# A change to a kernel

A Trainium2 kernel in raw Bass. Each change is traced through the code before it is run; then its result is given, and at the end why.

## The inputs

From the reference program:

~~~python
D_MODEL = 1024
BATCH = 1
SEQ = 256
DEPTH = 2
NORM_EPS = 1e-6
CONV_WIDTH = 4
DN_HEADS = 4
DN_HEAD_DIM = 128
DN_WIDTH = DN_HEADS * DN_HEAD_DIM
DN_CHUNK = 64
MB_HEADS = 4
MB_HEAD_DIM = 128
MB_WIDTH = MB_HEADS * MB_HEAD_DIM
MB_BLOCK = 256
MB_TOP_K = 3
MB_QUERY_BLOCK = 16
MB_SCALE = MB_HEAD_DIM ** -0.5
ROPE_THETA = 500000.0
ROPE_DIMS = MB_HEAD_DIM // 4
LRU_WIDTH = 512
LRU_GROUPS = 8
LRU_GROUP_DIM = LRU_WIDTH // LRU_GROUPS
LRU_C = 8.0
N_BRANCH = 3
FFN_HIDDEN = -(-8 * D_MODEL // (3 * 256)) * 256
IN_SPLIT_WIDTHS = (DN_WIDTH, DN_WIDTH, DN_WIDTH, DN_WIDTH, DN_HEADS, DN_HEADS,
                   MB_WIDTH, MB_WIDTH, MB_WIDTH, LRU_WIDTH, LRU_WIDTH, N_BRANCH * D_MODEL)
IN_COLS = sum(IN_SPLIT_WIDTHS)
kernel_name = 'hybrid_deltanet_moba_rglru_block'
~~~

The reference program's inputs, by name, type and shape:

~~~text
x: float32 [1, 256, 1024]
norm_mix: float32 [2, 1024]
w_in: float32 [2, 1024, 7688]
b_gate: float32 [2, 3072]
dn_conv: float32 [2, 4, 1536]
dn_a_log: float32 [2, 4]
dn_dt_bias: float32 [2, 4]
dn_norm: float32 [2, 128]
dn_out: float32 [2, 512, 1024]
mb_out: float32 [2, 512, 1024]
lru_conv_w: float32 [2, 4, 512]
lru_conv_b: float32 [2, 512]
lru_w_r: float32 [2, 8, 64, 64]
lru_b_r: float32 [2, 512]
lru_w_i: float32 [2, 8, 64, 64]
lru_b_i: float32 [2, 512]
lru_lambda: float32 [2, 512]
lru_out: float32 [2, 512, 1024]
w_o: float32 [2, 1024, 1024]
norm_ffn: float32 [2, 1024]
ffn_in: float32 [2, 1024, 5632]
ffn_down: float32 [2, 2816, 1024]
norm_final: float32 [1024]
~~~

## The kernel

This version passes the check below. Parts that the changes do not touch are left out, as marked.

~~~python
from contextlib import ExitStack
import numpy as np
import concourse.bass as bass
from concourse import mybir
F32 = mybir.dt.float32
F32R = mybir.dt.float32r
I32 = mybir.dt.int32
ALU = mybir.AluOpType
ACT = mybir.ActivationFunctionType
AX = mybir.AxisListType.X
P = 128
D = 1024
T = 256
L = 2
# ... lines 15 to 20 left out
KT = D // P
HALF = 1024
C_IN = 30
C_Y = 6
C_WO = 4
PAIRS = FFN // 256
C_FFN = 3 * PAIRS
CH = C_IN + C_Y + C_WO + C_FFN
NH = 2 * CH
FFN0 = C_IN + C_Y + C_WO
RING = 5
AHEAD = RING - 1
ROOT = -27.0 / 1024
MV0 = 26
CONVS, LX = (2, 3, 4, 5, 0, 1), (12, 13)
AT = {2: 4, 6: 6, 3: 8, 7: 10, 4: 12, 8: 14, 5: 16, 9: 18, 0: 20, 14: 22, 1: 24, 12: 30, 13: 32, 15: 34}
GATE0 = 36
FM = sorted(AT, key=AT.get)
CHUNK = {AT[c] // 2: c for c in FM}
TQ, TK, TV, TMQ, TMK, TMV, TLX, TLY, TZ, TG = 0, 4, 8, 12, 16, 20, 24, 28, 32, 36
NT = 60
OFF = {}
def _place(names):
    at = 0
    for name, n in names:
        OFF[name] = at
        at += n
    return at
NPAR = _place([("conv", 16 * TAPS), ("convb", 4), ("br", 4), ("bi", 4), ("lam", 4),
               ("dnorm", 1), ("alog", 4), ("dtb", 4), ("wr", 512), ("wi", 512)])
CON = {}
_at = 0
for _n, _k in [("causal", 128), ("fold", 8), ("cos", 256), ("sin", 256), ("tri", 128), ("eye", 64),
               ("up1", 64), ("up2", 64), ("up4", 64), ("up8", 64), ("up16", 64), ("up32", 64)]:
    CON[_n] = _at
    _at += _k
NCON = _at
class Signal:
    def __init__(self, sem, name, known):
        self.sem, self.name = sem, name
        self.marks = known.get(name, {})
        self.n, self.new, self.layer = 0, {}, -1
    def up(self, step=None, layer=None):
        self.n += 1
        if step is not None:
            self.mark(step, layer)
        return self.sem, 1
    def mark(self, step, layer=None):
        self.new[self.layer if layer is None else layer, step] = self.n
    def at(self, layer, step):
# ... lines 71 to 77 stand in the diff
            return ctx.enter_context(nc.sbuf_tensor(name, shape, dt))
        def sem(name):
            return ctx.enter_context(nc.semaphore(name))
        raw = sb("raw", [P, RING, HALF])
        whi = sb("whi", [P, RING, HALF], F32R)
        wlo = sb("wlo", [P, RING, HALF], F32R)
        x = sb("x", [P, 2, D])
        ahi = sb("ahi", [P, KT, T], F32R)
        alo = sb("alo", [P, KT, T], F32R)
        proj = sb("proj", [P, NT, T])
        bhi = sb("bhi", [P, 12, T], F32R)
        blo = sb("blo", [P, 12, T], F32R)
        con = sb("con", [P, NCON])
        ident = sb("ident", [P, P])
        par = sb("par", [P, NPAR])
        nrm = sb("nrm", [P, 2 * L * KT])
        tmp = sb("tmp", [P, 2, 2 * T])
        tmq = sb("tmq", [P, 2 * T])
        Tm = sb("Tm", [P, 8, SUB])
        Rm = sb("Rm", [P, 8, SUB])
        Rs = sb("Rs", [P, 4, SUB])
        inv = sb("inv", [P, 8, P])
        attnT = sb("attnT", [P, 8, P])
        Vb = sb("Vb", [P, 8, HD])
        Kend = sb("Kend", [P, HEADS, HD])
        small = sb("small", [P, 312])
        wab = sb("wab", [P, KT, 16], F32R)
        rab = sb("rab", [P, L, KT, 8])
        bank = [ctx.enter_context(nc.psum_tensor(f"bank{i}", [P, 512], F32)) for i in range(8)]
        loaded_raw = [sem(f"loaded_raw{i}") for i in range(RING)]
        loaded_x = [sem(f"loaded_x{i}") for i in range(2)]
        loaded_final, loaded_ident = sem("loaded_final"), sem("loaded_ident")
        loaded_gb = [sem(f"loaded_gb{i}") for i in range(2)]
        loaded_con, loaded_nrm, loaded_par, loaded_ab = (sem(n) for n in ("loaded_con", "loaded_nrm", "loaded_par", "loaded_ab"))
# ... lines 112 to 117 stand in the diff
        PE = Signal(sem("tensor_done"), "pe", known)
        DV = Signal(sem("vector_done"), "dv", known)
        AC = Signal(sem("scalar_done"), "ac", known)
        PO = Signal(sem("gpsimd_done"), "po", known)
        signals = (PE, DV, AC, PO)
        block = ctx.enter_context(nc.Block())
        def c_(name, n=None, p=slice(0, P)):
            return con[p, CON[name]:CON[name] + n]
        def p_(name, i=0, n=1, p=slice(0, P)):
            return par[p, OFF[name] + i:OFF[name] + i + n]
        sm = {}
        at = 0
        for name, n in [("gcol", 8), ("bcol", 8), ("egc", 8), ("gneg", 8), ("mx", 8), ("rs", 8),
                        ("brh", 4), ("bih", 4), ("sp2", 4), ("sp4n", 4), ("nwh", 1), ("anex", 4), ("hr", 2), ("s2r", 2),
                        ("s4", 4), ("wn", 2), ("un", 2), ("v", 12), ("vabs", 12), ("e", 12), ("s", 12), ("s2", 12), ("acc", 12),
                        ("g", 8), ("ss", 2), ("nr", 2), ("ssk", 8), ("ssq", 8), ("sso", 8), ("kw", 8), ("kb", 8), ("kr", 8), ("sq", 3), ("rt", 1),
                        ("vsc", 8), ("qe", 8), ("ro", 8), ("n0", 16), ("n1", 16)]:
            sm[name] = small[:, at:at + n]
            at += n
        assert at <= 312
        def tiles(t, n, p=slice(0, P)):
            return proj[p, t:t + n, :]
        def flat(ap):
            return ap.rearrange("p a b -> p (a b)")
        def mat(t):
            return flat(tiles(t, 2)).rearrange("p (g c) -> p g c", g=8)
        def wide(t, n):
            return flat(tiles(t, n)).rearrange("p (g c) -> p g c", c=P)
        def over(ap, n):
            return ap.unsqueeze(1).broadcast_to([ap.shape[0], n, ap.shape[1]])
        def each(ap, n):
            return ap.unsqueeze(2).broadcast_to([ap.shape[0], ap.shape[1], n])
        ROT, AB, E1, NC, N01, CM, XM = 48, 44, 36, 40, 42, 44, 46
        SQJ, XS = 52, 36
        PR, PT, VTOK = 48, 54, 8
        VB32, VT, QB32, QT = 20, 56, 24, 44
        S1, WB, VN0, VN1, O1, OJ, OZ, ZT = 36, 16, 18, 38, 20, 24, 4, 4
        XC, TR, TI, A0, UU, HS = 12, 8, 0, 24, 20, 12
        MIX32, MIXT = 36, 44
        MIX, GB = 0, (16, 18)
        JUNK, FINAL, XW = 44, TZ, 8
        lower, upper = slice(0, 64), slice(64, 128)
        halves = ((0, lower), (1, upper))
        other = (upper, lower)
        quads = (slice(0, 4), slice(4, 8))
        def b3(i, g):
            return bank[i][:, :].rearrange("p (g c) -> p g c", g=g)
        def ffn_half(f):
            if f < 4:
                return "gu", 0, f
# ... lines 168 to 208 left out
        def gu_bank(j, t):
            return bank[(2 * j - 2 + t) % 3 if j else 4 + t]
        def in_bank(c):
            return bank[FM.index(c) % 2]
        def in_copied(c):
            if c in CONVS:
                return DV, ("conv", CONVS.index(c))
            if c in LX:
                return DV, ("xc", LX.index(c))
            return AC, ("in", c)
        def by_transfer(j):
            return 1 <= j < PAIRS - 1
        def hid_turned(j):
            return flat(tiles(HID + 2 * (j % 2), 2)) if by_transfer(j) else bank[3][:, :]
        def hid_count(l, j):
            return l * (PAIRS - 2) + j
        def xt_of(kt, t):
            return bank[6 + kt // 4][:, (kt % 4) * P:(kt % 4 + 1) * P] if t else bank[kt // 2][:, (kt % 2) * P:(kt % 2 + 1) * P]
        def landed(m):
            return loaded_raw[m % RING], 16 * (m // RING + 1)
        @block.sync
        def _(sp):
            def load(m):
                if m >= RING:
                    sp.wait_ge(*DV.at("w", ("lo", m - RING)))
                sp.dma_start(raw_of(m), wstream[m // 2, :, (m % 2) * HALF:(m % 2 + 1) * HALF]).then_inc(loaded_raw[m % RING], 16)
            sp.dma_start(x[:, 0, :], x_in[:, 0, :]).then_inc(loaded_x[0], 16)
            load(0)
            sp.dma_start(x[:, 1, :], x_in[:, 1, :]).then_inc(loaded_x[1], 16)
            load(1)
            sp.wait_ge(loaded_x[0], 16)
            load(2)
            sp.wait_ge(loaded_raw[0], 16)
            load(3)
            sp.dma_start(rab[:, :, :, :], ab_in).then_inc(loaded_ab, 16)
            sp.wait_ge(loaded_x[1], 16)
            sp.dma_start(con[:, :], consts).then_inc(loaded_con, 16)
            load(4)
            for l in range(L):
                if l:
                    sp.wait_ge(*DV.at(l - 1, ("mixed", 3)))
                sp.dma_start(par[:, :], params[l]).then_inc(loaded_par, 16)
                for k in range(NH):
                    j, r = divmod(k - 2 * FFN0 - 6, 6)
                    if r == 0 and by_transfer(j):
                        for t in range(2):
                            sp.wait_ge(*DV.at(l, ("hid32", j, t)))
                            for a in range(4):
                                sp.dma_start(turned[j % 2, :, :, t * P + 32 * a:t * P + 32 * a + 32].rearrange("b c r -> c b r"),
                                             proj[32 * a:32 * a + 32, TH + 2 * (j % 2) + t, :].rearrange("c (b r) -> c b r", r=32)).then_inc(written_hid, 16)
                    if r == 1 and by_transfer(j):
# ... lines 260 to 265 stand in the diff
                            sp.dma_start(vturn.rearrange("b c (g q) -> c g b q", q=P)[:, :, :, 32 * a:32 * a + 32],
                                         flat(tiles(VB32, 4, slice(32 * a, 32 * a + 32))).rearrange("c (g b k) -> c g b k", g=8, b=4)
                                         ).then_inc(written_v, 16)
                    if k == 27:
                        sp.wait_ge(written_v, 64 * (l + 1))
                        sp.dma_start(flat(tiles(VT, 4)), vturn.rearrange("b c n -> (b c) n")).then_inc(loaded_v, 16)
                    if k == 36:
                        sp.wait_ge(*DV.at(l, "q32"))
                        for a in range(4):
                            sp.dma_start(qturn.rearrange("b c (g q) -> c g b q", q=P)[:, :, :, 32 * a:32 * a + 32],
                                         flat(tiles(QB32, 4, slice(32 * a, 32 * a + 32))).rearrange("c (g b k) -> c g b k", g=8, b=4)
                                         ).then_inc(written_q, 16)
                    if k == 38:
                        sp.wait_ge(written_q, 64 * (l + 1))
                        sp.dma_start(flat(tiles(QT, 4)), qturn.rearrange("b c n -> (b c) n")).then_inc(loaded_q, 16)
                    if k == 40:
                        sp.wait_ge(*DV.at(l, "probs32"))
                        for a in range(4):
                            sp.dma_start(probs.rearrange("b c (g q) -> c g b q", q=P)[:, :, :, 32 * a:32 * a + 32],
                                         flat(tiles(PT, 6, slice(32 * a, 32 * a + 32))).rearrange("c (g b k) -> c g b k", g=12, b=4)
                                         ).then_inc(written_probs, 16)
                    if k == 41:
                        sp.wait_ge(written_probs, 64 * (l + 1))
                        sp.dma_start(flat(tiles(PR, 6)), probs.rearrange("b c n -> (b c) n")).then_inc(loaded_probs, 16)
                    if k == 70:
                        for t in range(2):
                            sp.wait_ge(*DV.at(l, ("mix32", t)))
                            for a in range(4):
                                sp.dma_start(mixture[:, :, t * P + 32 * a:t * P + 32 * a + 32].rearrange("b c r -> c b r"),
                                             flat(tiles(MIX32 + 2 * t, 2, slice(32 * a, 32 * a + 32))).rearrange("c (b r) -> c b r", r=32)).then_inc(written_mix, 16)
                        sp.wait_ge(written_mix, 128 * (l + 1))
                        sp.dma_start(tiles(MIXT, 4), mixture.rearrange("(f b) c t -> (b c) f t", f=4)).then_inc(loaded_mix, 16)
                    if l * NH + k + RING < NM:
                        load(l * NH + k + RING)
                    for e in range(6):
                        if k == (GATE0 + 5, GATE0 + 2)[e] if e < 2 else k == GATE0 + 4 * e + 1:
                            sp.wait_ge(*(DV.at(l, ("gate", e - 2, 1)) if e > 1 else PE.at(l, "o0" if e else ("vn", 1))))
                            sp.dma_start(flat(tiles(GB[e % 2], 2)), gbias[l, e]).then_inc(loaded_gb[e % 2], 16)
                    if l == L - 1 and k == 2 * FFN0:
                        sp.wait_ge(*DV.at(l, ("mixed", 3)))
                        sp.dma_start(flat(tiles(FINAL, 4)), final).then_inc(loaded_final, 16)
            sp.wait_ge(*AC.at(L, ("out", 0)))
            sp.wait_ge(*DV.at(L, ("out", 0)))
            sp.dma_start(out[:, 0, :], x[:, 0, :]).then_inc(stored, 16)
            sp.wait_ge(*DV.at(L, ("out", 1)))
            sp.dma_start(out[:, 1, 512:D], x[:, 1, 512:D]).then_inc(stored, 16)
            sp.wait_ge(stored, 48)
        @block.tensor
        def _(pe):
            def products(dst, wcol, m, hi, lo, first, last):
                pe.matmul(dst, whi_of(m)[:, wcol], hi, start=first, stop=False, skip_group_check=True)
# ... lines 317 to 542 left out
                    if q == 0 and t == 0:
                        pe.wait_ge(*AC.at(l, "kend"))
                    ins = token_half(l, k, q, t, bank[6 + t][:, :])
                    if q == 3:
                        ins.then_inc(*PE.up(("mv", t)))
                if q < 3:
                    ins.then_inc(*PE.up(("bulk", k)))
                else:
                    PE.mark(("bulk", k))
            def gate_tokens(l, k):
                e, q = divmod(k - GATE0, 4)
                for t in range(2):
                    if q == 0:
                        if e > 1:
                            pe.wait_ge(*DV.at(l, ("gate", e - 2, t)))
                        elif e == 1:
                            pe.wait_ge(*(AC.at(l, ("vn", 1)) if t else DV.at(l, "o1")))
                        else:
                            pe.wait_ge(*(AC.at(l, ("in", 15)) if t else DV.at(l, ("xc", 1))))
                    ins = token_half(l, k, q, t, gate_bank(e, t)[:, :])
                    if q == 3:
                        ins.then_inc(*PE.up(("gate", e, t)))
                if q < 3:
                    ins.then_inc(*PE.up(("bulk", k)))
                else:
                    PE.mark(("bulk", k))
            def turn_mixed(l, hf):
                for t in range(2):
                    pe.wait_ge(*DV.at(l, ("mixf", hf, t)))
                    for f in range(4):
                        ins = pe.transpose(mix_turned(hf, f // 2)[:, (f % 2) * T + t * P:(f % 2) * T + (t + 1) * P],
                                           mix_tiles(t, hf)[:, f * P:(f + 1) * P], ident[:, :])
                ins.then_inc(*PE.up(("mixT", hf)))
            def exact(dst, lhsT, rhs, start=True, stop=True):
                return pe.matmul(dst, lhsT, rhs, start=start, stop=stop, skip_group_check=True)
            def turn(b, j, src):
                return pe.transpose(b3(b + j // 4, 4)[:, j % 4, :], src, ident[:, :])
            def side(l, k):
                if k == 3:
                    pe.wait_ge(*DV.at(l, "wab"))
                    for kt in range(KT):
                        pe.matmul(bank[3][0:16, 0:T], wab[:, kt, :], ahi[:, kt, :], start=kt == 0, stop=False, skip_group_check=True)
                        ins = pe.matmul(bank[3][0:8, 0:T], wab[:, kt, 0:8], alo[:, kt, :], start=False, stop=kt == KT - 1, skip_group_check=True)
                    ins.then_inc(*PE.up("ab"))
                if k == 4:
                    pe.wait_ge(loaded_con, 16)
                    pe.wait_ge(*DV.at(l, "abrows"))
                    for m in range(2):
                        ins = exact(bank[3][:, T + 8 * m:T + 8 * m + 8], proj[0:16, AB, m * P:(m + 1) * P], c_("fold", 8, slice(0, 16)))
                    ins.then_inc(*PE.up("abT"))
# ... lines 593 to 604 stand in the diff
                        h, m = divmod(g, 2)
# ... lines 606 to 612 stand in the diff
                        ins = exact(b3(4 + g // 4, 4)[:, g % 4, :], tok, tok)
                    ins.then_inc(*PE.up("kk"))
                if k == 29:
                    pe.wait_ge(*DV.at(l, ("silu", 5)))
                    for g in range(8):
                        h, m = divmod(g, 2)
                        tok = slice(m * P, (m + 1) * P)
                        ins = exact(b3(2 + g // 4, 4)[:, g % 4, :], proj[:, TK + h, tok], proj[:, TQ + h, tok])
                    ins.then_inc(*PE.up("qk"))
                if 19 <= k <= 28:
                    i, part = divmod(k - 19, 2)
                    if part == 0:
                        pe.wait_ge(*DV.at(l, ("level", i)))
                        for g in range(4):
                            for a, pa in halves:
                                exact(b3(4, 8)[pa, g, :], mat(CM)[pa, g, :], Tm[pa, g, :])
                            for a, pa in halves:
                                ins = exact(b3(5, 8)[other[a], 4 + g, :], mat(CM)[pa, 4 + g, :], Tm[pa, 4 + g, :])
                        ins.then_inc(*PE.up(("X", i)))
                    else:
                        pe.wait_ge(*AC.at(l, ("xcopy", i)))
                        for g in range(4):
                            for a, pa in halves:
                                exact(b3(4, 8)[pa, g, :], mat(XM)[pa, g, :], Rm[pa, g, :])
                            for a, pa in halves:
                                ins = exact(b3(5, 8)[pa, 4 + g, :], mat(XM)[other[a], 4 + g, :], Rs[other[a], g, :])
                        ins.then_inc(*PE.up(("RX", i)))
                if k == 29:
                    pe.wait_ge(*DV.at(l, "blocks"))
                    for g in range(4):
                        exact(b3(4, 8)[upper, g, :], mat(N01)[lower, g, :], Tm[lower, g, :])
                        ins = exact(b3(4, 8)[lower, 4 + g, :], mat(N01)[lower, 4 + g, :], Tm[lower, 4 + g, :])
                    ins.then_inc(*PE.up("XN"))
                if k == 30:
                    pe.wait_ge(*AC.at(l, "xn"))
                    for g in range(4):
                        exact(b3(5, 8)[lower, g, :], mat(XM)[upper, g, :], inv[upper, g, SUB:P])
                        ins = exact(b3(4, 8)[lower, 4 + g, :], mat(XM)[lower, 4 + g, :], Rs[lower, g, :])
                    ins.then_inc(*PE.up("corner"))
                if k == 31:
                    pe.wait_ge(*DV.at(l, "attn"))
                    pe.wait_ge(*DV.at(l, ("rope", 1)))
                    pe.wait_ge(*AC.at(l, "vb"))
                    pe.wait_ge(*AC.at(l, ("mv", 1)))
                    for h in range(HEADS):
                        exact(b3(6, 4)[:, h, :], proj[:, TMQ + h, 0:P], proj[:, TMK + h, 0:P])
                        ins = exact(bank[2 + h // 2][:, (h % 2) * T:(h % 2 + 1) * T], proj[:, TMQ + h, P:T], proj[:, TMK + h, :])
                    ins.then_inc(*PE.up("scores"))
                if k == 42:
                    pe.wait_ge(loaded_probs, 16 * (l + 1))
                    pe.wait_ge(*AC.at(l, "tanh_i"))
                    vt, pt = wide(VTOK, 4), wide(PR, 6)
# ... lines 665 to 671 left out
                if k == 31:
                    pe.wait_ge(*DV.at(l, "inverse"))
                    for h in range(HEADS):
                        ins = exact(b3(7, 4)[:, h, :], inv[:, 2 * h, :], Vb[:, 2 * h, :])
                    ins.then_inc(*PE.up(("vn", 0)))
                if k == 32:
                    pe.wait_ge(*AC.at(l, ("vn", 0)))
                    for h in range(HEADS):
                        ins = exact(b3(5, 4)[:, h, :], Kend[:, h, :], wide(VN0, 2)[:, h, :])
                    ins.then_inc(*PE.up("state"))
                    for h in range(HEADS):
                        ins = exact(b3(4, 4)[:, h, :], attnT[:, 2 * h, :], wide(VN0, 2)[:, h, :])
                    ins.then_inc(*PE.up("o0"))
                if k == 34:
                    pe.wait_ge(*AC.at(l, "state"))
                    pe.wait_ge(*DV.at(l, "masked"))
                    for h in range(HEADS):
                        ins = exact(b3(7, 4)[:, h, :], proj[:, TK + h, P:T], wide(S1, 2)[:, h, :])
                    ins.then_inc(*PE.up("ks"))
                if k == 35:
                    for h in range(HEADS):
                        ins = exact(b3(6, 4)[:, h, :], proj[:, TQ + h, P:T], wide(S1, 2)[:, h, :])
                    ins.then_inc(*PE.up("qs"))
                if k == 36:
                    pe.wait_ge(*DV.at(l, "w"))
                    for h in range(HEADS):
                        ins = exact(b3(7, 4)[:, h, :], inv[:, 2 * h + 1, :], wide(WB, 2)[:, h, :])
                    ins.then_inc(*PE.up(("vn", 1)))
                if k == 37:
                    pe.wait_ge(*AC.at(l, ("vn", 1)))
                    for h in range(HEADS):
                        ins = exact(b3(5, 4)[:, h, :], attnT[:, 2 * h + 1, :], wide(VN1, 2)[:, h, :])
# ... lines 704 to 718 left out
                if k == 43:
                    pe.wait_ge(*DV.at(l, "gated"))
                    for h in range(HEADS):
                        for m in range(2):
                            ins = turn(4, 2 * h + m, wide(OZ, 4)[:, 4 * m + h, :])
# ... lines 724 to 728 left out
            for l in range(L):
# ... lines 730 to 732 left out
                for k in range(NH):
# ... lines 734 to 786 left out
                    else:
                        f = k - 2 * FFN0
                        kind, j, q = ffn_half(f)
                        if kind == "gu" and j == 0:
                            if q % 2:
                                gate_up_first(l, k, q, lambda: x_transpose(l, "ffn", 1))
                        elif kind == "gu":
# ... lines 794 to 803 left out
        def _(act):
# ... lines 805 to 844 left out
                hi(l * NH + 3)
                x_scaled(l, 0)
                for c in range(2):
                    x_round(l, "mix", 2 * l, 0, (4, 5) if c else range(4))
                    act.wait_ge(*DV.at(l, ("mix", "x", 1, c)))
                    square(l, 1, c)
                x_round(l, "mix", 2 * l, 0, (6, 7))
                x_scaled(l, 1)
                x_round(l, "mix", 2 * l, 1, range(KT))
            def ffn_norm(l):
                for t in range(2):
                    x_round(l, "ffn", 2 * l + 1, t, range(KT))
                for t in range(2):
                    squares("ffn", t)
            def wab_hi(l):
                if l == 0:
                    act.wait_ge(loaded_ab, 16)
                act.copy(wab[:, :, 0:8], rab[:, l, :, :]).then_inc(*AC.up("wabh"))
            def squares(step, t):
                act.activation(flat(tiles(JUNK + 4 * t, 4)), x[:, t, :], ACT.Square,
                               accum_out=sm["ss"][:, t:t + 1]).then_inc(*AC.up((step, "sq", t)))
            def taps(l, k):
                if k in CONV_AT:
                    c = CONV_AT.index(k)
                    act.wait_ge(*PE.at(l, ("bulk", k - 1)))
                    if c >= 2:
                        act.wait_ge(*DV.at(l, ("silu", c - 2)))
                    for i in range(2):
                        act.activation(tmp[:, c % 2, i * T:(i + 1) * T], in_bank(CONVS[c])[:, i * T:(i + 1) * T], ACT.Copy,
                                       scale=p_("conv", TAPS * (2 * CONVS[c] + i) + 3)).then_inc(*AC.up(("tap", c)))
                if k in (AT[12] + 2, AT[13] + 2):
                    c = CHUNK[k // 2 - 1]
                    act.wait_ge(*PE.at(l, ("bulk", k - 1)))
                    if c == 12:
                        act.wait_ge(*PE.at(l, "scores"))
                    for i in range(2):
                        t = 2 * (c - 12) + i
                        act.activation(proj[:, XC + t, :], in_bank(c)[:, i * T:(i + 1) * T], ACT.Identity, bias=p_("convb", t),
                                       scale=p_("conv", TAPS * (12 + t) + 3)).then_inc(*AC.up(("xtap", c - 12)))
            def side(l, k):
                if k == 0:
                    wab_hi(l)
                if k == 3:
                    act.wait_ge(loaded_par, l * 16 + 16)
                    act.activation(sm["anex"], p_("alog", 0, 4), ACT.Exp).then_inc(*AC.up("anex"))
                if k == 5:
                    act.wait_ge(*DV.at(l, "aabs"))
                    act.activation(sm["e"], sm["vabs"], ACT.Exp, scale=-1.0).then_inc(*AC.up())
                    act.activation(sm["bcol"], sm["bcol"], ACT.Tanh, scale=0.5).then_inc(*AC.up("aexp"))
                if k - 1 in CONV_AT:
# ... lines 895 to 906 stand in the diff
                    act.wait_ge(*PE.at(l, "kT"))
                    for g in range(8):
                        act.activation(wide(SQJ, 4)[:, g, :], b3(6 + g // 4, 4)[:, g % 4, :], ACT.Square,
                                       accum_out=sm["ssk"][:, g:g + 1]).then_inc(*AC.up())
                    AC.mark("ssk")
                if k == 39:
                    act.wait_ge(loaded_q, 16 * (l + 1))
                    for g in range(8):
                        act.activation(wide(QT, 4)[:, g, :], wide(QT, 4)[:, g, :], ACT.Square,
                                       accum_out=sm["ssq"][:, g:g + 1]).then_inc(*AC.up())
                    AC.mark("ssq")
                if k == 16:
                    act.wait_ge(*DV.at(l, "kb"))
                    act.wait_ge(*AC.at(l, "decays"))
                    for g in range(8):
                        act.activation(wide(E1, 4)[:, g, :], wide(E1, 4)[:, g, :], ACT.Copy, scale=sm["kb"][:, g:g + 1]).then_inc(*AC.up("decay"))
                    act.wait_ge(*AC.at(l, "decay"))
                    for h in range(HEADS):
                        act.activation(Kend[:, h, :], b3(6 + h // 2, 4)[:, 2 * h % 4, :], ACT.Copy, scale=wide(E1, 4)[:, 2 * h, P - 1:P]).then_inc(*AC.up("kend"))
                if 20 <= k <= 29 and k % 2 == 0:
                    act.wait_ge(*DV.at(l, ("level", (k - 20) // 2)))
                    for a, pa in halves:
                        act.copy(Rs[other[a], :, :], Rm[pa, 4:8, :]).then_inc(*AC.up())
                    act.wait_ge(*PE.at(l, ("X", (k - 20) // 2)))
                    for b, gs in enumerate(quads):
                        act.copy(mat(XM)[:, gs, :], b3(4 + b, 8)[:, gs, :]).then_inc(*AC.up(("xcopy", (k - 20) // 2)))
                if k == 30:
                    act.wait_ge(*DV.at(l, "blocks"))
                    act.copy(Rs[lower, :, :], inv[upper, 4:8, SUB:P]).then_inc(*AC.up())
                    act.wait_ge(*PE.at(l, "XN"))
                    for pa, gs in ((upper, quads[0]), (lower, quads[1])):
                        act.copy(mat(XM)[pa, gs, :], b3(4, 8)[pa, gs, :]).then_inc(*AC.up("xn"))
                if k == 33:
                    act.wait_ge(*PE.at(l, "state"))
                    act.copy(flat(tiles(S1, 2)), bank[5][:, :]).then_inc(*AC.up("state"))
                if k == 29:
                    act.wait_ge(loaded_v, 16 * (l + 1))
                    act.wait_ge(*DV.at(l, "vsc"))
                    for g in range(8):
                        act.activation(Vb[:, g, :], wide(VT, 4)[:, g, :], ACT.Copy, scale=sm["vsc"][:, g:g + 1]).then_inc(*AC.up("vb"))
                if k in (AT[6] + 2, AT[7] + 2, AT[8] + 2, AT[9] + 2, AT[14] + 2, AT[15] + 2):
                    c = CHUNK[k // 2 - 1]
                    act.wait_ge(*PE.at(l, ("bulk", k - 1)))
                    if c < 10:
                        for i in range(2):
                            rows = slice(32 * (2 * (c % 2) + i), 32 * (2 * (c % 2) + i) + 32)
                            act.copy(proj[rows, ROT + 2 * (c // 8), :], in_bank(c)[rows, i * T:(i + 1) * T]).then_inc(*AC.up(("rows", c)))
                    act.copy(flat(tiles(2 * c, 2)), in_bank(c)[:, :]).then_inc(*AC.up(("in", c)))
                if k == MV0 + 4:
                    for t in range(2):
                        act.wait_ge(*PE.at(l, ("mv", t)))
                        act.copy(flat(tiles(VTOK + 2 * t, 2)), bank[6 + t][:, :]).then_inc(*AC.up(("mv", t)))
                if k == 33:
                    act.wait_ge(*DV.at(l, "rowmax"))
                    pr = flat(tiles(PR, 6))
                    for g in range(8):
                        a, b = (g * P, g * P + P) if g < 4 else (512 + (g - 4) * T, 512 + (g - 3) * T)
                        act.activation(pr[:, a:b], pr[:, a:b], ACT.Exp, bias=sm["mx"][:, g:g + 1], scale=HD ** -0.5,
# ... lines 965 to 981 left out
                if k in (41, 46):
                    w, dst, bias = ("wi", TI, "bih") if k == 41 else ("wr", TR, "brh")
                    act.wait_ge(*PE.at(l, w))
                    for t in range(2):
                        act.activation(proj[:, dst + t, :], bank[2][:, t * T:(t + 1) * T], ACT.Tanh,
                                       bias=sm[bias][:, t:t + 1], scale=0.5).then_inc(*AC.up())
                    for t in range(2, 4):
                        for a, pa in halves:
                            act.activation(proj[pa, dst + t, :], bank[3][other[a], (t - 2) * T:(t - 1) * T], ACT.Tanh,
                                           bias=sm[bias][pa, t:t + 1], scale=0.5).then_inc(*AC.up())
                    AC.mark("tanh_i" if k == 41 else "tanh_r")
                if k == 39:
                    for m in range(2):
                        if m:
                            act.wait_ge(*DV.at(l, "o1"))
                        for h in range(HEADS):
                            act.activation(wide(OJ, 4)[:, 4 * m + h, :], wide(O1, 2)[:, h, :] if m else b3(4, 4)[:, h, :], ACT.Square,
                                           accum_out=sm["sso"][:, 2 * h + m:2 * h + m + 1]).then_inc(*AC.up())
                    AC.mark("osq")
                if k == 47:
                    act.wait_ge(*AC.last())
                    for t in range(4):
                        act.activation(proj[:, A0 + t, :], proj[:, TR + t, :], ACT.Exp,
                                       bias=sm["sp4n"][:, t:t + 1], scale=sm["sp4n"][:, t:t + 1]).then_inc(*AC.up())
                if k == 48:
                    act.wait_ge(*AC.last())
                    for t in range(4):
                        act.activation(proj[:, TR + t, :], proj[:, TR + t, :], ACT.Tanh,
                                       bias=sm["sp2"][:, t:t + 1], scale=sm["sp2"][:, t:t + 1]).then_inc(*AC.up())
# ... lines 1011 to 1082 left out
            act.dma_start(nrm[:, :], norms).then_inc(loaded_nrm, 16)
            act.dma_start(ident[:, :], ident_in).then_inc(loaded_ident, 16)
# ... lines 1085 to 1101 left out
            for t, pieces in ((0, PIECES[3:]), (1, PIECES[:3])):
# ... lines 1103 to 1108 left out
                act.activation(sm["rt"], sm["sq"][:, i:i + 1], ACT.Sqrt, bias=sm["un"][:, t:t + 1], scale=MEAN).then_inc(*AC.up(("root", t)))
# ... lines 1110 to 1115 left out
        def _(dv):
# ... lines 1117 to 1250 left out
            def last_update():
# ... lines 1252 to 1282 left out
                step(dv.tensor_scalar(tiles(FINAL, 4), tiles(FINAL, 4), ROOT, None, ALU.mult), "final")
# ... lines 1284 to 1303 left out
            def side(l, k):
# ... lines 1305 to 1338 left out
                if k == 11:
                    dv.wait_ge(*PE.at(l, "gcum"))
                    step(dv.tensor_copy(sm["gcol"], bank[3][:, 0:8]))
                    step(dv.tensor_scalar(sm["gneg"], bank[3][:, 0:8], -1.0, None, ALU.mult), "gcol")
# ... lines 1343 to 1352 left out
                if k == 5:
                    for t in range(2):
                        dv.wait_ge(*AC.at(l, ("tz", t)))
                        step(dv.scalar_tensor_tensor(out=flat(tiles(TZ + 2 * t, 2)), in0=flat(tiles(ZT + 2 * t, 2)), scalar=1.0,
                                                     in1=bank[4 + t][:, :], op0=ALU.add, op1=ALU.mult), ("zs", t))
# ... lines 1358 to 1369 left out
                if k == 17:
                    dv.wait_ge(*PE.at(l, "kk"))
                    dv.wait_ge(*AC.at(l, "decay"))
                    for b in range(2):
                        gs = slice(4 * b, 4 * b + 4)
                        for a, pa in halves:
                            cs = slice(SUB * a, SUB * a + SUB)
                            step(dv.tensor_tensor(mat(NC)[pa, gs, :], b3(4 + b, 4)[pa, :, cs], wide(E1, 4)[pa, gs, cs], ALU.mult))
                    for b in range(2):
                        gs = slice(4 * b, 4 * b + 4)
                        step(dv.tensor_tensor(mat(N01)[lower, gs, :], b3(4 + b, 4)[lower, :, SUB:P], wide(E1, 4)[lower, gs, SUB:P], ALU.mult), "n01")
# ... lines 1381 to 1394 left out
                if k == 30:
                    dv.wait_ge(*PE.at(l, "qk"))
                    for b in range(2):
                        gs = slice(4 * b, 4 * b + 4)
                        step(dv.tensor_tensor(attnT[:, gs, :], b3(2 + b, 4), wide(E1, 4)[:, gs, :], ALU.mult), "attn")
                if 20 <= k <= 29:
# ... lines 1401 to 1405 left out
                    elif i < 4:
                        dv.wait_ge(*PE.at(l, ("RX", i)))
                        for b, gs in enumerate(quads):
                            step(dv.tensor_tensor(Rm[:, gs, :], Rm[:, gs, :], b3(4 + b, 8)[:, gs, :], ALU.subtract))
                        settle()
                        step(dv.transpose(flat(Tm[:, :, :]), flat(Rm[:, :, :])), ("level", i + 1))
                    else:
                        dv.wait_ge(*PE.at(l, ("RX", i)))
                        for a, pa in halves:
                            for b, gs in enumerate(quads):
                                step(dv.tensor_tensor(inv[pa, gs, SUB * a:SUB * a + SUB], Rm[pa, gs, :], b3(4 + b, 8)[pa, gs, :], ALU.subtract))
# ... lines 1417 to 1422 left out
                if k == 31:
                    dv.wait_ge(*PE.at(l, "corner"))
                    for b, gs in enumerate(quads):
                        step(dv.tensor_scalar(inv[lower, gs, SUB:P], b3(5 - b, 8)[lower, gs, :], -1.0, None, ALU.mult), "inverse")
                if k == 35:
# ... lines 1428 to 1430 left out
                    for h in range(HEADS):
                        step(dv.scalar_tensor_tensor(out=wide(WB, 2)[:, h, :], in0=b3(7, 4)[:, h, :], scalar=sm["n1"][:, h:h + 1],
                                                     in1=Vb[:, 2 * h + 1, :], op0=ALU.mult, op1=ALU.add), "w")
                if k == 38:
                    dv.wait_ge(*PE.at(l, "qs"))
                    for h in range(HEADS):
                        step(dv.tensor_scalar(wide(O1, 2)[:, h, :], b3(6, 4)[:, h, :], sm["egc"][:, 2 * h + 1:2 * h + 2], None, ALU.mult))
# ... lines 1438 to 1440 left out
                if k == 36:
                    dv.wait_ge(*DV.at(l, "probs"))
# ... lines 1443 to 1449 left out
                if k == 41:
                    settle()
                    for m in range(2):
                        for h in range(HEADS):
                            step(dv.scalar_tensor_tensor(out=wide(OZ, 4)[:, 4 * m + h, :], in0=wide(O1, 2)[:, h, :] if m else b3(4, 4)[:, h, :],
                                                         scalar=sm["ro"][:, 2 * h + m:2 * h + m + 1], in1=wide(TZ, 4)[:, 4 * m + h, :],
# ... lines 1456 to 1478 left out
                if k == 32:
# ... lines 1480 to 1482 left out
                    step(dv.tensor_tensor(p0, b3(6, 4), over(c_("causal", 128), 4), ALU.add))
# ... lines 1484 to 1496 left out
                if k == 34:
# ... lines 1498 to 1504 left out
                    step(dv.tensor_tensor(p1, p1, each(sm["rs"][:, 4:8], T), ALU.mult), "probs")
# ... lines 1506 to 1634 left out
            step(dv.tensor_scalar(mixw, mixw, ROOT, None, ALU.mult), "norms")
# ... lines 1636 to 1656 left out
        def _(po):
            for l in range(L):
                PO.layer = l
                po.wait_ge(*AC.at(l, "dif"))
                po.affine_select(wide(E1, 4), wide(E1, 4), [[0, 8], [1, P]], ALU.is_ge, -1e4, base=0, channel_multiplier=-1).then_inc(*PO.up("causal"))
# ... lines 1662 to 1686 left out
def kernel(x, norm_mix, w_in, b_gate, dn_conv, dn_a_log, dn_dt_bias, dn_norm, dn_out, mb_out,
# ... lines 1688 to 1691 left out
    A = np.asarray
    win = A(w_in)
    turned = win.copy()
    for base in (2056, 2568):
        for h in range(HEADS):
            head = win[:, :, base + P * h:base + P * h + P]
            turned[:, :, base + P * h:base + P * h + P] = np.roll(head, 32 * h, axis=2)
    stream = np.zeros((L * CH, P, 2 * HALF), np.float32)
    wi = _columns(turned).reshape(L, KT, P, C_IN, 256).transpose(0, 3, 2, 1, 4).reshape(L, C_IN, P, 2 * HALF)
# ... lines 1701 to 1704 left out
    wo = A(w_o).reshape(L, C_WO, 2, P, D).transpose(0, 1, 3, 2, 4).reshape(L, C_WO, P, 2 * HALF)
    fi = A(ffn_in).reshape(L, 2, 4, P, 2, PAIRS, 256).transpose(0, 5, 1, 3, 2, 4, 6).reshape(L, PAIRS, 2, P, 2 * HALF)
    fd = A(ffn_down).reshape(L, PAIRS, 2, P, D).transpose(0, 1, 3, 2, 4).reshape(L, PAIRS, P, 2 * HALF)
    for l in range(L):
        s = stream[l * CH:(l + 1) * CH]
        s[0:2], s[MV0 // 2:MV0 // 2 + 2] = z[l], mv[l]
        for c in FM:
            s[AT[c] // 2] = wi[l][c]
        s[GATE0 // 2:C_IN] = gates[l]
        s[C_IN:C_IN + C_Y] = ys[l]
        s[C_IN + C_Y:FFN0] = wo[l]
        s[FFN0:FFN0 + 2] = fi[l, 0]
        for j in range(1, PAIRS):
            s[FFN0 + 3 * j - 1:FFN0 + 3 * j + 1], s[FFN0 + 3 * j + 1] = fi[l, j], fd[l, j - 1]
        s[CH - 1] = fd[l, PAIRS - 1]
    par = np.zeros((L, P, NPAR), np.float32)
    def put(name, a):
        par[:, :a.shape[1], OFF[name]:OFF[name] + a.shape[2]] = a
    def tiled(a, n):
        return A(a).reshape(L, n, P).transpose(0, 2, 1)
    cw = np.concatenate([A(dn_conv), A(lru_conv_w)], 2).reshape(L, TAPS, 16, P)
    put("conv", cw.transpose(0, 3, 2, 1).reshape(L, P, 64))
    put("convb", tiled(lru_conv_b, 4))
    put("br", tiled(lru_b_r, 4))
    put("bi", tiled(lru_b_i, 4))
    put("lam", tiled(lru_lambda, 4))
    put("dnorm", A(dn_norm).reshape(L, P, 1))
    put("alog", np.broadcast_to(A(dn_a_log).reshape(L, 1, 4), (L, P, 4)))
    put("dtb", np.broadcast_to(A(dn_dt_bias).reshape(L, 1, 4), (L, P, 4)))
    for name, w in (("wr", A(lru_w_r)), ("wi", A(lru_w_i))):
        w = w.reshape(L, 4, 2, 64, 64)
        for t in range(4):
            for g in range(2):
                par[:, 64 * g:64 * g + 64, OFF[name] + P * t + 64 * g:OFF[name] + P * t + 64 * g + 64] = w[:, t, g]
    nm, nf = tiled(norm_mix, KT), tiled(norm_ffn, KT)
    norms = np.concatenate([w[l] for l in range(L) for w in (nm, nf)], 1)
    gbias = np.ascontiguousarray(np.broadcast_to(A(b_gate).reshape(L, 6, 1, 512), (L, 6, P, 512)))
    final = np.broadcast_to(A(norm_final)[None, :], (P, D))
    ab = win[:, :, 2048:2056].reshape(L, KT, P, 8).transpose(2, 0, 1, 3)
    xs = A(x).reshape(2, P, D).transpose(1, 0, 2)
    arrays = {"stream_dram": stream, "params_dram": par, "gbias_dram": gbias, "consts_dram": _constants(),
              "norms_dram": np.ascontiguousarray(norms), "final_dram": np.ascontiguousarray(final),
              "x_dram": np.ascontiguousarray(xs), "ident_dram": np.eye(P, dtype=np.float32),
              "ab_dram": np.ascontiguousarray(ab)}
    known = {}
    for _ in range(3):
        nc = bacc.Bacc("TRN2", target_bir_lowering=False, num_devices=1)
        args = [nc.dram_tensor(n, a.shape, mybir.dt.from_np(a.dtype), kind="ExternalInput").ap() for n, a in arrays.items()]
        args.append(nc.dram_tensor("mixture_dram", (16, 32, T), F32, kind="Internal").ap())
        args.append(nc.dram_tensor("turned_dram", (2, 8, 32, T), F32, kind="Internal").ap())
# ... lines 1755 to 1760 stand in the diff
    y = np.asarray(r.results[0]["out_dram"])
    return np.ascontiguousarray(y.transpose(1, 0, 2)).reshape(1, T, D)
~~~

## The check

Each version is built for the chip and then run in the instruction-level simulator with its race detector on. The run must end, and the outputs must be finite and agree with the reference within bounds. A version can fail by a data race, a semaphore race, a deadlock, NaN or inf, wrong values, a read of memory that it has not written, or a refusal by the build. The simulator fills memory that was never written with NaN and refuses most reads of bytes that still belong to an earlier tile.

## Change 1, to the kernel above

~~~diff
--- before.py
+++ after.py
@@ -71,7 +71,7 @@
         return self.sem, self.marks.get((layer, step), 1)
     def last(self, back=0):
         return self.sem, self.n - back
-def build(nc, wstream, params, gbias, consts, norms, final, x_in, ident_in, ab_in, mixture, turned, probs, vturn, qturn, out, known):
+def build(nc, wstream, params, gbias, consts, norms, final, x_in, ident_in, ab_in, mixture, turned, probs, vturn, qturn, gsum, out, known):
     ctx = ExitStack()
     with ctx:
         def sb(name, shape, dt=F32):
@@ -112,6 +112,7 @@
         stored = sem("stored")
         written_mix, loaded_mix = sem("written_mix"), sem("loaded_mix")
         written_hid, loaded_hid = sem("written_hid"), sem("loaded_hid")
+        written_g, loaded_g = sem("written_g"), sem("loaded_g")
         written_v, loaded_v = sem("written_v"), sem("loaded_v")
         written_q, loaded_q = sem("written_q"), sem("loaded_q")
         written_probs, loaded_probs = sem("written_probs"), sem("loaded_probs")
@@ -260,6 +261,12 @@
                         sp.wait_ge(written_hid, 128 * hid_count(l, j))
                         sp.dma_start(proj[:, HID + 2 * (j % 2):HID + 2 * (j % 2) + 2, :],
                                      turned[j % 2].rearrange("(f b) c t -> (b c) f t", f=2)).then_inc(loaded_hid, 16)
+                    if k == 15:
+                        sp.wait_ge(*DV.at(l, "gcol"))
+                        sp.dma_start(gsum.rearrange("g q -> q g"), sm["gcol"]).then_inc(written_g, 16)
+                    if k == 16:
+                        sp.wait_ge(written_g, 16 * (l + 1))
+                        sp.dma_start(flat(tiles(E1, 4)), gsum.rearrange("g q -> (g q)").partition_broadcast(P)).then_inc(loaded_g, 16)
                     if k == 25:
                         sp.wait_ge(*DV.at(l, "v32"))
                         for a in range(4):
@@ -593,12 +600,6 @@
                 if k == 10:
                     pe.wait_ge(*DV.at(l, "grow"))
                     exact(bank[3][:, 0:8], c_("tri", P), sm["g"]).then_inc(*PE.up("gcum"))
-                if k == 11:
-                    pe.wait_ge(*DV.at(l, "gcol"))
-                    pe.wait_ge(*DV.at(l, ("zs", 1)))
-                    for g in range(8):
-                        ins = turn(4, g, sm["gcol"][:, g:g + 1].broadcast_to([P, P]))
-                    ins.then_inc(*PE.up("gbc"))
                 if k == 12:
                     pe.wait_ge(*DV.at(l, ("silu", 1)))
                     for g in range(8):
@@ -606,7 +607,7 @@
                         ins = turn(6, g, proj[:, TK + h, m * P:(m + 1) * P])
                     ins.then_inc(*PE.up("kT"))
                 if k == 15:
-                    pe.wait_ge(*AC.at(l, "dif"))
+                    pe.wait_ge(*DV.at(l, ("zs", 1)))
                     for g in range(8):
                         h, m = divmod(g, 2)
                         tok = proj[:, TK + h, m * P:(m + 1) * P]
@@ -895,12 +896,12 @@
                     c = CONV_AT.index(k - 1)
                     act.wait_ge(*DV.at(l, ("conv", c)))
                     act.activation(tmq[:, :], tmp[:, c % 2, :], ACT.Tanh, scale=0.5).then_inc(*AC.up(("tanh", c)))
-                if k == 12:
-                    act.wait_ge(*PE.at(l, "gbc"))
+                if k == 14:
+                    act.wait_ge(loaded_g, 16 * (l + 1))
                     for g in range(8):
-                        act.activation(wide(E1, 4)[:, g, :], b3(4 + g // 4, 4)[:, g % 4, :], ACT.Identity, bias=sm["gneg"][:, g:g + 1]).then_inc(*AC.up("dif"))
+                        act.activation(wide(E1, 4)[:, g, :], wide(E1, 4)[:, g, :], ACT.Identity, bias=sm["gneg"][:, g:g + 1]).then_inc(*AC.up("dif"))
                     act.activation(sm["egc"], sm["gcol"], ACT.Exp).then_inc(*AC.up())
-                if k == 13:
+                if k == 15:
                     act.wait_ge(*PO.at(l, "causal"))
                     act.activation(wide(E1, 4), wide(E1, 4), ACT.Exp).then_inc(*AC.up("decays"))
                 if k == 13:
@@ -1755,6 +1756,7 @@
         args.append(nc.dram_tensor("probs_dram", (4, 32, 12 * P), F32, kind="Internal").ap())
         args.append(nc.dram_tensor("vturn_dram", (4, 32, 8 * P), F32, kind="Internal").ap())
         args.append(nc.dram_tensor("qturn_dram", (4, 32, 8 * P), F32, kind="Internal").ap())
+        args.append(nc.dram_tensor("gsum_dram", (8, P), F32, kind="Internal").ap())
         o = nc.dram_tensor("out_dram", (P, 2, D), F32, kind="ExternalOutput").ap()
         known = build(nc, *args, o, known)
     r = run_bass_kernel_spmd(nc, [arrays], core_ids=[0])
~~~

### Trace

1. The diff, hunk by hunk:
 - `build` gains a DRAM argument `gsum`.
 - Semaphores `written_g` and `loaded_g` are added.
 - SP at k=15 waits for DV "gcol" and stores `sm["gcol"]` ([128, 8]) to `gsum`. SP at k=16 waits for `written_g` and broadcasts `gsum` into tiles E1 = 36..39.
 - PE k=11 is removed: two waits (DV "gcol", DV ("zs", 1)) and eight transposes into banks 4 and 5.
 - PE k=15 replaces the wait on AC "dif" with DV ("zs", 1).
 - ACT's "dif" block moves from k=12 to k=14, waits on `loaded_g`, and works in place on E1. "decays" moves from 13 to 15.
 - The driver appends `gsum_dram` (8, 128) after `qturn_dram`.

2. Arguments. The call is `build(nc, *args, o, known)`, and the signature ends `vturn, qturn, gsum, out, known`. The appended tensor is last in `args`, just before `o`, so it binds to `gsum`.

3. Layout. The old code computed `turn(4, g, gcol[:, g] broadcast)`, giving out[i, j] = gcol[j, g] at columns g*128+j. The store views `gsum` as "q g", so gsum[g, q] = gcol[q, g]. The load flattens (g q) to 1024 elements and repeats them over 128 partitions, giving E1[i, g*128+q] = gcol[q, g]. The destination `flat(tiles(E1, 4))` is [128, 4*256 = 1024]. For g=0, g=3 and g=7 the columns start at 0, 384 and 896, which is where `wide(E1, 4)[:, g, :]` looks. ACT then adds `gneg` per partition, as before. Values match.

4. Are the DMA operands legal? The store's DRAM side has last step 128, so it becomes one 4-byte descriptor per element: 1024 over 16 engines, 64 each plus completion. The Trainium skill's DMA page says a strided last dim lowers to one descriptor per element, and its HWDGE limit is 65,535 per engine. The SBUF side takes partitions from dim 0 only. The load's source repeats by a zero step, and the skill allows a source to repeat. Both are fp32, with no cast. Legal by that page; whether the builder asks for an explicit permission for strided stores is not shown.

5. Semaphore counts. `written_g` gets 16 per layer, and SP waits for 16 then 32. `loaded_g` gets 16 per layer, and ACT waits for 16 then 32. Layer 1's store is issued only after DV's layer-1 "gcol", so no two increments of one semaphore are in flight together. Each wait is the full count, which is what the skill's DMA page requires before data counts as landed. The store-to-load order through DRAM is held by the `written_g` wait.

6. Does SP's new wait stop the weight ring? At iteration k, SP issues load(k+5) after its special work, and that load waits for DV "lo" of half k. Reaching k=15 means load(19) is issued. SP then waits for "gcol", made by DV at k=11 from PE "gcum" at k=10. Those need halves around 10, plus whatever look-ahead conversion ACT and DV do; `AHEAD = 4` puts that at 14 or 15, and halves to 19 are already requested. Reaching k=16 needs load(20), hence lo(15).

7. Does ACT's wait at k=14 close a cycle? ACT waits for `loaded_g`, which needs SP at k=16, which needs lo(15), which needs hi(15). With a prologue reaching `hi(l * NH + 3)` and AHEAD 4, hi(15) belongs to about ACT k=11, before k=14; lo(15) belongs to about DV k=11. DV's printed waits at k=11 ask for PE "gcum" only. The convert loop itself is left out, but PE needs half 15 by k=15, so it is converted ahead. No cycle in the printed lines.

8. Could a DV wait on "decays" now block? ACT at k=15 waits first for DV ("conv", c) of CONV_AT: AT values 4, 8, 12 give taps at 6, 10, 14, so conv 2 is needed at k=15. A DV wait for "decays" before conv 2 would be circular. The first printed DV reader is k=17, which waits for "decay" (ACT k=16); PE "kk" at k=15 no longer waits for ACT. ACT k=16 also needs DV "kb", whose lines are left out; its inputs by name are ssk (still ACT k=13) and bcol. Nothing printed makes a cycle.

9. Banks 4 and 5 at "kk". The earlier occupants are the z products, read by ACT for ("tz", t) and by DV for ("zs", t). DV waits for ("tz", t) before each zs, so the new wait on ("zs", 1) covers both readers on both banks. The removed transposes and their ACT read are gone, so "dif" is no longer needed there.

10. Waits lost with PE k=11. The wait on "gcol" also covered DV's read of bank 3. Printed later writes to bank 3 start at "qk", k=29, after DV ("silu", 5). That silu belongs to the conv at AT 24, well after DV k=11, and DV finishes in queue order. Between these, products go to banks 0 and 1 (those of `mv_tokens` to 6 and 7), kT to 6 and 7, "kk" and the solver to 4 and 5. "kk" reads TK, covered by PE's k=12 wait on ("silu", 1). Closed for printed lines.

11. Who last touched tiles 36..39 before the DMA write? XS = 36 holds scaled x, read by PE transposes that precede "gcum" in PE order; DV "gcol" waits for "gcum", and SP waits for "gcol". In layer 1, MIX32 = 36 was read by SP's own DMAs, and SP waited for `written_mix`. S1 and VN1 are read by PE in layer 0, before layer 1's "gcum". The write is ordered after all of them.

12. After the write: ACT reads E1 under `loaded_g`. Pool waits for AC "dif" and does its select, ACT "decays" waits for PO "causal", and "decay" waits for "decays". In place per g, each element is read and written by one instruction.

13. Reuse in layer 1. DV rewrites `gcol` while layer 0's store might still be reading it? The store ended before `written_g`, then the load, `loaded_g`, "dif", "decays", "decay", and DV k=17 waited for "decay". That chain precedes layer 1's write. The same chain orders layer 1's store to `gsum` after layer 0's load.

14. `egc` is now written at ACT k=14. The printed reader is DV k=38, behind DV's k=17 wait on "decay", issued after `egc` on ACT. Closed.

15. Weighing: the riskiest new access is the DMA write of E1, closed by the SP waits on "gcol" and `written_g` and ACT's wait on `loaded_g`. What remains is a left-out DV wait that might be circular, and a builder objection to the element-strided store. Neither is shown, so the forecast is that it passes.

Verdict before the run: it passes the check (chance of passing: 77 in 100).

### Result

The version was refused by the build.

~~~text
ValueError: Your last dimension for gsum_dram ap.ap=[[1, 128], [128, 8]] isn't contiguous! This results in O(n) DMAs for 1 element each. Fix or silence with `dma_start(..., allow_slow_non_contiguous=True)` or `with nc.allow_non_contiguous_dma(reason=...)`, which add [1, 1] padding
  line 1761, in kernel: known = build(nc, *args, o, known)
  line 230, in build: @block.sync
  line 266, in _: sp.dma_start(gsum.rearrange("g q -> q g"), sm["gcol"]).then_inc(written_g, 16)
~~~

## Trying a fix

The build refuses the store at line 266. Step 4 left open whether such a store needs permission. After `gsum.rearrange("g q -> q g")` the access pattern is [[1, 128], [128, 8]]: the last dimension has 8 elements at step 128, so the store makes 1024 one-element runs. The change added this line to turn `sm["gcol"]`, [128, 8], on its way to DRAM. Permitting the pattern would only silence the check, and storing [128, 8] as it stands would move the stride into the load. A repair that leaves no strided DMA can supply [8, 128] rows on chip. PE at k=10 can form them from the operands of "gcum" exchanged: g.T @ tri is the transpose of tri.T @ g. DV can copy them to the free E1 before it marks "gcol".

~~~diff
--- before.py
+++ after.py
@@ -264,5 +264,5 @@
                     if k == 15:
                         sp.wait_ge(*DV.at(l, "gcol"))
-                        sp.dma_start(gsum.rearrange("g q -> q g"), sm["gcol"]).then_inc(written_g, 16)
+                        sp.dma_start(gsum, proj[0:8, E1, 0:P]).then_inc(written_g, 16)
                     if k == 16:
                         sp.wait_ge(written_g, 16 * (l + 1))
@@ -600,4 +600,5 @@
                 if k == 10:
                     pe.wait_ge(*DV.at(l, "grow"))
+                    exact(bank[3][0:8, P:2 * P], sm["g"], c_("tri", P))
                     exact(bank[3][:, 0:8], c_("tri", P), sm["g"]).then_inc(*PE.up("gcum"))
                 if k == 12:
@@ -1340,4 +1341,5 @@
                 if k == 11:
                     dv.wait_ge(*PE.at(l, "gcum"))
+                    step(dv.tensor_copy(proj[0:8, E1, 0:P], bank[3][0:8, P:2 * P]))
                     step(dv.tensor_copy(sm["gcol"], bank[3][:, 0:8]))
                     step(dv.tensor_scalar(sm["gneg"], bank[3][:, 0:8], -1.0, None, ALU.mult), "gcol")
~~~

Both sides of the store now have 128 contiguous elements per row, and the load's last dimension was already contiguous. "gcum" covers both products and "gcol" both new accesses. `written_g` orders the store's read of E1 before the load overwrites it. Columns 128 to 255 of bank 3 last held "ab", read before "grow". The new risks are an unseen user of E1 around k=11 and a circular wait in left-out DV lines; both seem modest. Chance of passing: 77 in 100.

The patched version passed the check.

The run confirms that the contiguous store builds and that values and ordering pass; the load's `partition_broadcast(P)` was accepted unchanged. The patched version was not run on a chip. The patch cures the fault: no strided store remains, and the broadcast through DRAM is kept. It gives up nothing of the change, but adds one product and one copy per layer. That E1 is free when DV copies into it at k=11 rests partly on left-out lines.

## Why change 1 failed

The rule that decides the case is the builder's: in a raw Bass kernel like this one, a DMA access pattern with a strided last dimension, such as this store's step of 128, is refused unless the program permits otherwise. It comes from the build's message. The Trainium skill's DMA page gives the cost of breaking it, one descriptor per element, and advises a contiguous last dimension.

Before the change no such view existed: "gcol" stayed on chip, and the eight PE transposes at k=11 turned it into banks 4 and 5.

On a chip. The build refuses this version, so no program exists and nothing reaches a chip.

The trace in hindsight. Step 4 went wrong. It found the deciding fact, "The store's DRAM side has last step 128, so it becomes one 4-byte descriptor per element", and then concluded "Legal by that page". It measured the store against the 65,535-descriptor limit and left the builder's permission as "not shown". The printed DRAM views of the other stores that change a layout, such as `vturn.rearrange("b c (g q) -> c g b q", q=P)[:, :, :, 32 * a:32 * a + 32]`, keep step 1 in the last dimension, and no printed `dma_start` passes a permission; that contrast made the new store stand out.

Step 15 repeated the doubt and ranked it as unshown. The trace named no second fault, and none appeared once the store was contiguous: the load's repeated source, which step 4 allowed, passed unchanged.

To carry over. When a change to a raw Bass kernel adds a DMA through a rearranged view, work out the last dimension's step; if it is above 1 and neither the call nor a `with` around it permits non-contiguous access, expect this builder to refuse it.
